# Two-layer block with RWKV, attention, convolution branches and feed-forward

A Trainium2 kernel in Tile, and a series of changes to it. Each change is traced through the code, then its result is given.

The kernel runs two layers, each with RWKV, attention and convolution branches that are merged, normalised and followed by a feed-forward block. `wload` brings weight blocks into SBUF and splits them into high and low F32R halves on ScalarE and on VectorE or GpSimd, and `mm3` accumulates three matmuls per block in a PSUM bank. `feature` mixes each projection with its two neighbours and stores it in `feat_d`; `rwkv_half` loads it back, and its `stage1` and `stage2` form decays, keys and chunk matrices for four head pairs in two directions. Tiles of one tag share a fixed number of slots, and the tile framework derives the semaphore waits from which instructions write and read each SBUF, PSUM or DRAM tile.

## The kernel

This version passes the check below. Parts that the changes do not touch are left out, as marked.

~~~python
from contextlib import ExitStack, contextmanager
import numpy as np
import concourse.bass as bass
import concourse.tile as tile
from concourse import mybir
from concourse._compat import with_exitstack
F32 = mybir.dt.float32
F32R = mybir.dt.float32r
ACTF = mybir.ActivationFunctionType
ALU = mybir.AluOpType
AX = mybir.AxisListType
PSUM = bass.MemoryType.PSUM
DRAM = bass.MemoryType.DRAM
D = 1024
T = 512
HT = 256
NL = 2
DFF = 2816
KF = DFF // 128
HEADS = 8
C = 64
CEXP = float(np.exp(-0.5))
ALPHA = float((2.0 * NL) ** 0.25)
LN_EPS = 1e-5
RMS_EPS = 1e-6
GN_EPS = 64e-5
SM_SCALE = float(96.0 ** -0.5)
_VEC = [("q_norm", 3), ("kv_norm", 2), ("conv_w", 12), ("rw_mu", 15), ("rw_w0", 8), ("rw_a0", 8), ("rw_k_k", 4),
        ("rw_k_a", 4), ("rw_r_k", 4), ("rw_gn_g", 4), ("rw_gn_b", 4), ("mod_b", 48), ("ln1_g", 8), ("ln1_b", 8),
        ("ln2_g", 8), ("ln2_b", 8)]
VOFF = {}
# ... lines 32 to 35 left out
NV = _o
M_CQ, M_CKV, M_KR, M_RW, M_CH, M_CB, M_CC, M_GT = 0, 3, 5, 6, 21, 25, 29, 33
R_WD, R_AD, R_K, R_R, R_V, R_GD = 0, 1, 2, 6, 10, 14
NM_IN = 57
M_START = 4
N_EARLY = (24, 24)
N_CONV = (2, 1)
BC = 4
X_AT = 0
N_FFN = 10
N_LN1 = (2, 7)
LATE_AT = (2, 4, 6, 8)
MG = 2
CP = 6
CONV_AT = (20, 4)
WO_EARLY = (2, 0)
MODS = ((((0, 2), (0, 3), (0, 4), (0, 5), (1, 0)), ((1, 1), (1, 2))), (((1, 3), (1, 4)), ((1, 5),)))
FLUSH = (30, 30)
DV = 0
ZS = 0
UB = 1
U3 = (1, 0)
VB = 1
END_D = 832
SHARE = ((3, 3, 0), (3, 5, 0))
@with_exitstack
def body(ctx: ExitStack, tc: tile.TileContext, A: dict, out: bass.AP, dbg=None, upto=None):
    nc = tc.nc
    pe, act, dve, pool, sp = nc.tensor, nc.scalar, nc.vector, nc.gpsimd, nc.sync
    cst = ctx.enter_context(tc.tile_pool(name="cst", bufs=1))
    ring = ctx.enter_context(tc.tile_pool(name="ring", bufs=3))
    xmp = ctx.enter_context(tc.tile_pool(name="xmp", bufs=1))
    psg = ctx.enter_context(tc.tile_pool(name="psg", bufs=2, space=PSUM))
    psp = [None]
    drp = ctx.enter_context(tc.tile_pool(name="drp", bufs=1, space=DRAM))
    extra = [0, 0]
    def pg():
        if extra[0]:
            extra[1] = (extra[1] + 1) % (extra[0] + 2)
            if extra[1] < extra[0]:
                return psp[0].tile([128, 512], F32, tag="x", name="pg", bufs=extra[0])
        return psg.tile([128, 512], F32, tag="g", name="pg")
    def pr(tag, bufs=1):
        return psp[0].tile([128, 512], F32, tag=tag, name="p_" + tag, bufs=bufs)
    @contextmanager
    def banks(name, lent=0):
        with tc.tile_pool(name=name, bufs=1, space=PSUM, reuse_waits="tile") as p:
            psp[0] = p
            extra[0] = lent
            yield
            psp[0] = None
            extra[0] = 0
    def ct(name, shape, dt=F32):
        return cst.tile(shape, dt, name=name, tag=name)
    def tap(name, ap):
        if dbg is not None and name in dbg:
            sp.dma_start(out=dbg[name], in_=ap)
    ident = ct("ident", [128, 128])
    ones = ct("ones", [128, 128])
    bones = ct("bones", [128, 128])
    mask = ct("mask", [128, 320])
    sel = ct("sel", [128, 128])
    sv = ct("sv", [128, NL, NV])
    mhalf = ct("mhalf", [128, 1])
    cvec = ct("cvec", [128, 8, 2])
    cs = ct("cs", [128, CP + 256])
    pick = ct("pick", [128, 8])
    ssq = ct("ssq", [128, 5, 4])
    rsd = ct("rsd", [128, 8])
    modT = [ct(f"modT{l}", [128, 6, 8, 2]) for l in range(NL)]
    hv = [ct(f"hv{l}", [128, 24]) for l in range(NL)]
    modA = ct("modA", [128, 8, 2])
    modB = ct("modB", [128, 8, 2])
    sp.dma_start(out=cvec, in_=A["cvec"])
    sp.dma_start(out=ident, in_=A["ident"])
    sp.dma_start(out=sv, in_=A["sv"])
    pool.memset(mhalf, -0.5)
    pool.memset(cs, 0.0)
    act.activation(out=cs[:, CP:].rearrange("p (k c) -> p k c", c=32)[:, :, 0:2], in_=cvec, func=ACTF.Silu)
    def col(l, name, i=0):
        o = VOFF[name] + i
        return sv[:, l, o:o + 1]
    for l in range(NL):
        w0 = VOFF["rw_w0"]
        dve.tensor_scalar(out=sv[:, l, w0:w0 + 16], in0=sv[:, l, w0:w0 + 16], scalar1=0.5, scalar2=None, op0=ALU.mult)
        ka = VOFF["rw_k_a"]
        dve.tensor_scalar(out=hv[l][:, 0:4], in0=sv[:, l, ka:ka + 4], scalar1=-0.5, scalar2=1.0, op0=ALU.mult,
                          op1=ALU.add)
        dve.tensor_scalar(out=sv[:, l, ka:ka + 4], in0=sv[:, l, ka:ka + 4], scalar1=0.5, scalar2=None, op0=ALU.mult)
        mu = VOFF["rw_mu"]
        dve.tensor_scalar(out=hv[l][:, 4:19], in0=sv[:, l, mu:mu + 15], scalar1=-1.0, scalar2=1.0, op0=ALU.mult,
                          op1=ALU.add)
        dve.tensor_scalar(out=sv[:, l, mu:mu + 15], in0=sv[:, l, mu:mu + 15], scalar1=0.5, scalar2=None, op0=ALU.mult)
    def dt_(name, shape):
        return drp.tile(shape, F32, name=name, tag=name)
    feat_d = [[dt_(f"feat{l}_{m}", [128, T]) for m in range(15)] for l in range(NL)]
# ... lines 132 to 136 left out
    br_d = [[[dt_(f"br{l}_{b}_{h}", [128, T]) for h in range(4)] for b in range(3)] for l in range(NL)]
    res_d = [[dt_(f"res{s}_{t}", [128, D]) for t in range(4)] for s in range(3)]
    modr_d = [dt_(f"modr{l}", [6, 2, D]) for l in range(NL)]
    cnt, share = [0], [3]
    def wload(src, shape, pl=None, tag=None, nb=None, to=None):
        w, n = shape[-1], int(np.prod(shape[1:]))
        raw = ring.tile([128, 1024], F32, tag="raw", name="raw", bufs=3)
        sp.dma_start(out=raw[:, :n].rearrange("p (a b) -> p a b", b=w), in_=src)
        his, los = [], []
        for i, o in enumerate(range(0, n, 512)):
            m = min(512, n - o)
            if to:
                hi, lo = (t[:, o:o + m] for t in to)
            else:
                p = pl or ring
                hi = p.tile([128, 512], F32R, tag=tag or "hi", name="hi", bufs=nb or 4)[:, 0:m]
                lo = p.tile([128, 512], F32R, tag=tag or "lo", name="lo", bufs=nb or 4)[:, 0:m]
            r = raw[:, o:o + m]
            cnt[0] += 1
            e = pool if share[0] and cnt[0] % share[0] == 0 else dve
            act.copy(out=hi, in_=r)
            e.tensor_tensor(out=lo, in0=r, in1=hi.bitcast(F32), op=ALU.subtract)
            his.append(hi)
            los.append(lo)
        def part(ts):
            return lambda k: ts[k * w // 512][:, k * w % 512:k * w % 512 + w]
        return part(his), part(los)
    def mm3(ps, wh, wl, xh, xl, first, last):
        pe.matmul(ps, wh, xh, start=first, stop=False, skip_group_check=True)
        pe.matmul(ps, wh, xl, start=False, stop=False, skip_group_check=True)
        pe.matmul(ps, wl, xh, start=False, stop=last, skip_group_check=True)
    def split(src, hi, lo, scale=None):
        if scale is None:
            act.copy(out=hi, in_=src)
            dve.tensor_tensor(out=lo, in0=src, in1=hi.bitcast(F32), op=ALU.subtract)
        else:
            act.mul(out=hi, in_=src, mul=scale)
            dve.scalar_tensor_tensor(out=lo, in0=src, scalar=scale, in1=hi.bitcast(F32), op0=ALU.mult,
                                     op1=ALU.subtract)
    def mod(ps, l, i, kk, j, pl=None):
        raw = (pl or ring).tile([128, 8, 128], F32, tag="raw", name="raw", bufs=8 if pl else 3)
        sp.dma_start(out=raw, in_=A["modw"][l, 8 * i + kk])
        for k in range(8):
            o = CP + 32 * k - 2 * j
            pe.matmul(ps[32 * (k % 4):32 * (k % 4) + 32, 0:128], cs[:, o:o + 32], raw[:, k],
                      start=(j == 0 and k < 4), stop=(k >= 4), skip_group_check=True)
    def mod_out(ps, n):
        row = cst.tile([128, 128], F32, tag="modrow", name="modrow", bufs=1)
        act.copy(out=row, in_=ps[:, 0:128])
        pe.matmul(ps[:, 128:128 + 2 * n], row, pick[:, 0:2 * n], start=True, stop=True)
        return ps[:, 128:128 + 2 * n].rearrange("p (j z) -> p j z", z=2)
    def mod_bias(l, i, k0, n):
        b = VOFF["mod_b"] + 8 * i + k0
        return sv[:, l, b:b + n].unsqueeze(2).to_broadcast([128, n, 2])
    def mod_rows(l, i, bank=None):
        pt = (bank or pg)()
        pe.transpose(pt[0:16, 0:128], modT[l][:, i].rearrange("p a z -> p (a z)"), ident)
        row = cst.tile([128, 128], F32, tag="modrow", name="modrow", bufs=1)[0:16]
        act.copy(out=row, in_=pt[0:16, 0:128])
        sp.dma_start(out=modr_d[l][i].rearrange("z (a p) -> a z p", p=128), in_=row)
    def mod_list(todo, bank=None):
        for l, i in todo:
            for k0 in range(0, 8, MG):
                ps = []
                for j in range(MG):
                    def f(l=l, i=i, k0=k0, j=j, ps=ps):
                        if j == 0:
                            ps.append((bank or pg)())
                        mod(ps[0], l, i, k0 + j, j)
                        if j == MG - 1:
                            dve.tensor_tensor(out=modT[l][:, i, k0:k0 + MG], in0=mod_out(ps[0], MG),
                                              in1=mod_bias(l, i, k0, MG), op=ALU.add)
# ... lines 209 to 211 left out
    def mod_cols(l, sub):
        sh, sc = modT[l][:, 3 * sub], modT[l][:, 3 * sub + 1]
        dve.tensor_scalar(out=modA, in0=sc, scalar1=1.0, scalar2=None, op0=ALU.add)
        ll, nm = (l, "ln1") if sub else (l - 1, "ln2")
        g = sv[:, ll, VOFF[nm + "_g"]:VOFF[nm + "_g"] + 8].unsqueeze(2).to_broadcast([128, 8, 2])
        b = sv[:, ll, VOFF[nm + "_b"]:VOFF[nm + "_b"] + 8].unsqueeze(2).to_broadcast([128, 8, 2])
        dve.tensor_tensor(out=modB, in0=modA, in1=b, op=ALU.mult)
        dve.tensor_tensor(out=modB, in0=modB, in1=sh, op=ALU.add)
        dve.tensor_tensor(out=modA, in0=modA, in1=g, op=ALU.mult)
# ... lines 221 to 235 left out
    def new_xm():
        return (xmp.tile([128, 8, T], F32R, tag="xh", name="xh"), xmp.tile([128, 8, T], F32R, tag="xl", name="xl"))
    def pow_mhalf(out_, in_, n):
        e = mhalf[0:out_.shape[0]]
        for _ in out_.shape[2:]:
            e = e.unsqueeze(2)
        e = e.to_broadcast(list(out_.shape))
        pool.tensor_tensor(out=out_, in0=in_, in1=e, op=ALU.pow)
    def bcast_rows(src, stg):
        t = stg.tile([128, D], F32, tag="bc", name="bc", bufs=BC)
        act.dma_start(out=t, in_=src.partition_broadcast(128))
        return t
    def residual(z, acc, gz, xr, stg):
        st = stg.tile([128, 2, 6], F32, tag="st", name="st", bufs=2)
# ... lines 250 to 254 left out
        mv = stg.tile([128, 2], F32, tag="mv", name="mv", bufs=2)
        dve.bn_aggr(out=mv, in_=st)
        rs = stg.tile([128, 3], F32, tag="rs", name="rs", bufs=2)
# ... lines 258 to 260 left out
    def post(l, sub, accs, stg, dst, res_in, res_out):
# ... lines 262 to 266 left out
        def res_load(tt):
            xrs[tt] = stg.tile([128, D], F32, tag="xr", name="xr", bufs=2)
            sp.dma_start(out=xrs[tt], in_=res_in(tt))
# ... lines 270 to 278 left out
        def end(tt):
# ... lines 280 to 282 left out
            zt = stg.tile([128, D], F32, tag="zt", name="zt", bufs=2)
            mv, rs = residual(zt, accs[tt], gz[1], xr, stg)
            xo = stg.tile([128, D], F32, tag="xfo", name="xo", bufs=2)
# ... lines 286 to 298 left out
        def one(tt):
# ... lines 300 to 305 left out
            zt = stg.tile([128, D], F32, tag="zt", name="zt", bufs=2)
            mv, rs = residual(zt, accs[tt], gz[z], xr, stg)
            xf = stg.tile([128, 8, 128], F32, tag="xfo", name="xf", bufs=2)
            for h in range(2):
                s = slice(h * 512, (h + 1) * 512)
                dve.tensor_scalar(out=zt[:, s], in0=zt[:, s], scalar1=mv[:, 0:1], scalar2=rs[:, 1:2], op0=ALU.subtract,
                                  op1=ALU.mult)
                to_fm(zt, tt, h, xf, dst)
            xo = stg.tile([128, D], F32, tag="xfo", name="xo", bufs=2)
            pool.tensor_tensor(out=xo, in0=zt, in1=gb, op=ALU.mult)
            pool.tensor_tensor(out=xo, in0=xo, in1=bb, op=ALU.add)
            if res_out(tt) is not None:
                sp.dma_start(out=res_out(tt), in_=xo)
        return end if last else one
    def gemm_in(l, m, xh, xl, c0, c1):
        wh, wl = wload(A["win"][l, m], [128, 8, 128])
        ps = pg()
        for k in range(8):
            mm3(ps[:, c0:c1], wh(k), wl(k), xh[:, k, c0:c1], xl[:, k, c0:c1], k == 0, k == 7)
        return ps
    def seg(a):
        return a.rearrange("p (s t) -> p s t", t=HT)
    def layer(l, xh=None, xl=None, pre=()):
# ... lines 329 to 334 left out
        def mod_step(n=1):
            for _ in range(n):
                f = next(mods, None)
                if f:
                    f()
        mix = ExitStack()
        with ExitStack() as rws:
            cp = rws.enter_context(tc.tile_pool(name=f"cv{l}", reuse_waits="tile", bufs=4, side="right"))
            def stage(name):
                return cp.tile([128, 2, HT + 2], F32, tag="sg", name=name)
            def rt(name, shape, dt=F32, bufs=1):
                return rp.tile(shape, dt, tag=name, name=name, bufs=bufs)
            def feature(m, ps):
                lat_only = last and (R_R <= m < R_V or m == R_GD)
                a = 1 if lat_only else 0
                pp = stage("pp")
                (dve if DV and l and m < R_K + 4 else pool).memset(pp[:, a:2, 0:HT + 2:HT + 1], 0.0)
                act.copy(out=pp[:, a:2, 1:HT + 1], in_=seg(ps)[:, a:2])
                nb = stage("nb")
                n_ = nb[:, a:2, 0:HT]
                pool.tensor_tensor(out=n_, in0=pp[:, a:2, 0:HT], in1=pp[:, a:2, 2:HT + 2], op=ALU.add)
                act.mul(out=pp[:, a:2, 1:HT + 1], in_=pp[:, a:2, 1:HT + 1], mul=hv[l][:, 4 + m:5 + m])
                dve.scalar_tensor_tensor(out=n_, in0=n_, scalar=col(l, "rw_mu", m), in1=pp[:, a:2, 1:HT + 1],
                                         op0=ALU.mult, op1=ALU.add)
                if m in (R_WD, R_GD):
                    act.activation(out=n_, in_=n_, func=ACTF.Tanh, scale=1.0 if m == R_WD else 0.5)
                if m == R_GD:
                    dve.tensor_scalar(out=n_, in0=n_, scalar1=0.5, scalar2=0.5, op0=ALU.mult, op1=ALU.add)
                sp.dma_start(out=seg(feat_d[l][m])[:, a:2], in_=n_)
                if last and R_K <= m < R_K + 4:
                    norms(l, rt, n_, stage("k2")[:, :, 0:HT], m - R_K, nst)
                if last and R_V <= m < R_GD:
                    by_token(m, n_, stage("vo").rearrange("p s t -> p (s t)")[:, 0:T])
            def by_token(m, v, o):
                pt = pr(f"c{m % 2}")
                for tt in range(4):
                    pe.transpose(pt[:, tt * 128:(tt + 1) * 128], v[:, tt // 2, (tt % 2) * 128:(tt % 2 + 1) * 128], ident)
                act.copy(out=o, in_=pt)
                c = slice((m - R_V) * 128, (m - R_V + 1) * 128)
                sp.dma_start(out=vtm_d[l][:, c].rearrange("(a p) c -> p a c", p=128),
                             in_=o.rearrange("p (a c) -> p a c", c=128))
# ... lines 376 to 378 left out
                m0 = M_START
            rp = rws.enter_context(tc.tile_pool(name=f"rw{l}", reuse_waits="tile", bufs=1))
            for n, w, bufs in (("kf", HT, 2), ("kk", HT, 2), ("rr", HT, 2), ("tw", HT, 2), ("ta", HT, 2), ("di", HT, 2),
                               ("bp", HT, 2), ("FM", 512, 2), ("fd", HT, 1),
                               ("lw", HT, 1 if U3[l] else 2), ("iv", 256, 1)) + ((("tms", 512, 2),) if last else (("pad", 2560, 1),)):
                rt(n, [128, w], bufs=bufs)
            if U3[l]:
# ... lines 386 to 390 left out
            mix.enter_context(banks(f"psm{l}", 0 if last else 1))
            late_f = [R_R, R_R + 1, R_R + 2, R_R + 3, R_GD] if last else []
            def feat_gemm(m):
                feature(m, pre[m - R_K] if 0 <= m - R_K < len(pre) else gemm_in(l, M_RW + m, xh, xl, HT if m in late_f else 0, T))
            order = [m for m in range(m0, 15) if m not in late_f]
            if last:
                order = order[R_K:R_K + 4] + order[:R_K] + order[R_K + 4:]
            n0 = order.index(R_WD if last else R_K + 4)
            for n, m in enumerate(order):
                feat_gemm(m)
                if n == n0 and not last:
                    for hp in range(4):
                        k_ = stage("kn")[:, :, 0:HT]
# ... lines 404 to 407 left out
            S = [None, None]
# ... lines 409 to 446 left out
            def gate(i):
                ps = gemm_in(l, M_GT + i, xh, xl, q0, T)
                gt = stage("gt")
                act.activation(out=gt[:, s0:2, 0:HT], in_=seg(ps)[:, s0:2], func=ACTF.Tanh, scale=0.5)
                sp.dma_start(out=seg(gate_d[l][i])[:, s0:2], in_=gt[:, s0:2, 0:HT])
# ... lines 452 to 486 left out
        gp = mid.enter_context(tc.tile_pool(name=f"mg{l}", reuse_waits="tile", bufs=1, side="right"))
        brt = [[gp.tile([128, 2, T], F32R, tag="bra", name="bra", bufs=4) for h in range(4)] if b == 0 else None
               for b in range(3)]
        acc, mg = [], {}
        def branch(b):
            if not acc:
                acc.extend(gp.tile([128, T], F32, tag="acc", name="acc", bufs=8) for m in range(8))
            if b:
                brt[b] = []
                for h in range(4):
                    t = gp.tile([128, T], F32, tag="gts", name="brs", bufs=3)
                    sp.dma_start(out=t[:, q0:T], in_=br_d[l][b][h][:, q0:T])
                    hl = gp.tile([128, 2, T], F32R, tag="br", name="br", bufs=4)
# ... lines 500 to 503 left out
        def merge(bi, b, m2):
            br = brt[b]
            wh, wl = wload(A["wo"][l, b, m2], [128, 4, 256])
            for j in range(2):
                m = 2 * m2 + j
                gt = gp.tile([128, T], F32, tag="gts", name="gts", bufs=3)
# ... lines 510 to 520 left out
        def early(n):
            for m2 in range(n):
                if m2 == 0:
                    branch(1)
                merge(0, 1, m2)
        with tc.tile_pool(name=f"att{l}", reuse_waits="tile", bufs=1) as ap:
            def at(name, shape, dt=F32, bufs=1):
                return ap.tile(shape, dt, tag=name, name=name, bufs=bufs)
            def t2(name, tag="t2", bufs=5):
                return ap.tile([128, T], F32, tag=tag, name=name, bufs=bufs)
# ... lines 531 to 559 left out
            qT = xmp.tile([128, HEADS, T], F32, tag="xh", name="qT")[0:96]
            kT = xmp.tile([128, HEADS, T], F32, tag="xl", name="kT")[0:96]
            def rotate(dst, ps, lat_only):
                if not lat_only:
                    act.copy(out=dst[64:96, 0:HT], in_=ps[64:96, 0:HT])
                t1 = at("rot", [128, HT])
                dve.tensor_tensor(out=t1[64:96], in0=ps[96:128, HT:T], in1=rope[96:128], op=ALU.mult)
                dve.tensor_tensor(out=dst[64:96, HT:T], in0=ps[64:96, HT:T], in1=rope[64:96], op=ALU.mult)
                pool.tensor_tensor(out=dst[64:96, HT:T], in0=dst[64:96, HT:T], in1=t1[64:96], op=ALU.add)
# ... lines 569 to 626 left out
        s4p = ff.enter_context(tc.tile_pool(name=f"s4{l}", reuse_waits="tile", bufs=16))
        def s4(name, shape, dt=F32):
            return s4p.tile(shape, dt, tag="s4", name=name)
# ... lines 630 to 636 left out
        for k in range(8):
            raw = ring.tile([128, 1024], F32, tag="raw", name="raw", bufs=3)
# ... lines 639 to 645 left out
        with ff, tc.tile_pool(name=f"ff{l}", reuse_waits="tile", bufs=1) as fp, banks(f"psf{l}"):
            x2 = [fp.tile([128, 8, T], F32R, tag=t, name=t, bufs=1) for t in ("x2h", "x2l")]
            accs = {}
            for t, w, n in (("st", 12, 2), ("mv", 2, 2), ("rs", 3, 2), ("zt", D, 2), ("xfo", D, 2), ("bc", D, BC), ("xr", D, 2)):
                fp.tile([128, w], F32, tag=t, name=t, bufs=n)
            def pf():
                return pr("f", 6)
            def res1(tt):
                return A["xall"][tt * 128:(tt + 1) * 128] if l == 0 else res_d[1][tt]
            def x2_out(tt, part):
                return x2[part][:, :, tt * 128:(tt + 1) * 128]
            def staged(fin, one, src, xs):
# ... lines 658 to 663 left out
                for s in [slice(0, HT), slice(HT, T)] if src else []:
                    for i, w in enumerate(src):
                        if s.start == 0:
                            got.append((wload(w, [128, 8, 128]), pg()))
                        (wh, wl), ps = got[i]
                        for k in range(8):
                            mm3(ps[:, s], wh(k), wl(k), xs[0][:, k, s], xs[1][:, k, s], k == 0, k == 7)
                return [ps for _, ps in got]
            def wout(tt):
                t_ = slice(tt * 128, (tt + 1) * 128)
                bk = pg if tt == tts[0] else pf
                accs[tt] = [bk(), bk()]
                for h in range(2):
                    for k in range(8):
                        mm3(accs[tt][h], mgh[:, k, t_], mgl[:, k, t_], wo[h][k][:, 0], wo[h][k][:, 1], k == 0, k == 7)
            mods = mod_list(MODS[l][1], pg if l else pf)
            one = post(l, 0, accs, fp, x2_out, res1, lambda tt: res_d[0 if l == 0 else 2][tt])
            pw0 = staged(wout, one, () if l else (A["w13"][l, 0], A["w13"][l, KF]), x2)
            mod_step(N_LN1[l])
            hx = new_xm()
            hh = []
            for m in range(KF):
                pw = pw0 if m == 0 else []
                for i in range(len(pw), 2):
                    wh, wl = wload(A["w13"][l, i * KF + m], [128, 8, 128])
                    ps = pf()
                    for k in range(8):
                        mm3(ps[:, q0:T], wh(k), wl(k), x2[0][:, k, q0:T], x2[1][:, k, q0:T], k == 0, k == 7)
                    pw.append(ps)
                su = fp.tile([128, T], F32, tag="xr", name="su", bufs=2)
                act.activation(out=su[:, q0:T], in_=pw[0][:, q0:T], func=ACTF.Silu)
                dve.tensor_tensor(out=su[:, q0:T], in0=su[:, q0:T], in1=pw[1][:, q0:T], op=ALU.mult)
                if m < 8:
# ... lines 697 to 700 left out
                split(su[:, q0:T], hl[0][:, q0:T], hl[1][:, q0:T])
                hh.append(hl)
                if m < N_FFN:
                    mod_step()
            accs = {tt: [bk(), bk()] for tt, bk in zip(tts, (pg, pf, pf, pf) if l == 0 else (pf, pf))}
            late = [fp.tile([128, 4, 1024], F32R, tag=t, name="late", bufs=1) for t in ("x2h", "x2l")]
            G = 5
            ws = {}
            def ffn2(tt, k, hs=(0, 1)):
                t_ = slice(tt * 128, (tt + 1) * 128)
                for h in hs:
                    s = slice(h * 512, (h + 1) * 512)
                    mm3(accs[tt][h], hh[k][0][:, t_], hh[k][1][:, t_], ws[k][0](h), ws[k][1](h), k == 0,
                        k == KF - 1)
            def w2load(k):
                j = k - (KF - 4)
                ws[k] = wload(A["ffn_w2"][l, k * 128:(k + 1) * 128].rearrange("p (h c) -> p h c", h=2), [128, 2, 512],
                              to=(late[0][:, j], late[1][:, j]) if j >= 0 else None)
            for k in range(KF - 4):
                w2load(k)
                if k < KF - G:
                    for tt in tts:
                        ffn2(tt, k)
                if k == FLUSH[l]:
                    mod_step(100)
                if k in LATE_AT:
                    w2load(KF - 4 + LATE_AT.index(k))
            def w2(tt):
                for hs in ((0,), (1,)):
                    for k in range(KF - G, KF):
                        ffn2(tt, k, hs)
            if last:
                one = post(l, 1, accs, fp, None, lambda tt: res_d[2][tt], lambda tt: out[(tt - 2) * 128:(tt - 1) * 128])
                staged(w2, one, (), None)
                return None
            nxt = new_xm()
            def nx_out(tt, part):
                return nxt[part][:, :, tt * 128:(tt + 1) * 128]
            one = post(l, 1, accs, fp, nx_out, lambda tt: res_d[0][tt], lambda tt: res_d[1][tt])
            pre = staged(w2, one, (A["win"][1, M_RW + R_K], A["win"][1, M_RW + R_K + 1]), nxt)
            mod_step(100)
        return nxt[0], nxt[1], pre
    def norms(l, rt, k_, sq, hp, st):
        act.activation(out=sq, in_=k_, func=ACTF.Square, scale=col(l, "rw_k_k", hp))
        if hp == 0:
            st["sum"] = pr("y")
# ... lines 747 to 756 left out
    def norms_t(rn, rt):
        prt = pr("y")
        for t in range(4):
            pe.transpose(prt[:, t * 128:(t + 1) * 128], rn[:, t].rearrange("p h e -> p (h e)"), ident)
        rnT = rt("rnT", [128, T])
        dve.tensor_copy(out=rnT, in_=prt)
        return rnT
    def rwkv_half(l, half, last, rt, S, rnT):
        read = not (last and half == 0)
        h0 = half * HT
        ncol = 128 if read else 64
        fd = feat_d[l]
        def fload(m, name, bufs):
            t = rt(name, [128, HT], bufs=bufs)
            sp.dma_start(out=t, in_=fd[m][:, h0:h0 + HT])
            return t
        if U3[l]:
            wa = rt("wa", [128, 2, 2, HT], F32R)
            for i, m in enumerate((R_WD, R_AD)):
                split(fload(m, "tw", 2), wa[:, i, 0], wa[:, i, 1])
        else:
            wa = [fload(R_WD, "twd", 1), fload(R_AD, "ad", 1)]
        sfx = "" if read else "a"
        AR = [rt(f"AR{z}{sfx}", [128, 2, 4, 4, ncol]) for z in range(2)]
        LB = rt(f"LB{sfx}", [128, 2, 4, 4, ncol])
        if not last:
            TM = [rt(f"TM{z}", [128, 4, 4, 128]) for z in range(2)]
        PC = rt("PC", [128, 2, 4, 4], bufs=2)
        again = rt("fd", [128, HT])
        pool.memset(again, 1.0)
        pool.memset(again[:, 0:HT:C], 0.0)
        def v4(a):
            return a.rearrange("p (j t) -> p j t", t=C)
        kks = {}
        def stage1(hp, z):
            if z == 0:
                kf = fload(R_K + hp, "kf", 2)
                pb = pr("u" if last else "c1")
                pe.matmul(pb[:, 0:HT], sel[32 * hp:32 * hp + 2], rnT[32 * hp:32 * hp + 2, h0:h0 + HT], start=True, stop=True)
                kk = rt("kk", [128, HT], bufs=2)
                dve.scalar_tensor_tensor(out=kk, in0=kf, scalar=col(l, "rw_k_k", hp), in1=pb[:, 0:HT], op0=ALU.mult,
                                         op1=ALU.mult)
                up = rt("lw", [128, 2, 128], bufs=1 if U3[l] else 2)
                for i, n in enumerate(("rw_w_up", "rw_a_up")):
                    sp.dma_start(out=up[:, i],
                                 in_=A[n][l].rearrange("z k n -> (z k) n")[:, hp * 128:(hp + 1) * 128])
                if U3[l]:
                    uhl = rt("uhl", [128, 2, 2, 128], F32R, UB)
                    act.copy(out=uhl[:, 0], in_=up)
                    pool.tensor_tensor(out=uhl[:, 1], in0=up, in1=uhl[:, 0].bitcast(F32), op=ALU.subtract)
                    up = uhl
                kks[hp] = (kf, kk, fload(R_R + hp, "rr", 2) if read else None, up)
            kf, kk, rr, up = kks[hp]
            rv = (lambda a: a) if z == 0 else (lambda a: a[:, ::-1])
            zz = slice(64 * z, 64 * z + 64)
            pu = pr("u" if last else f"c{z}")
            for i in range(2):
                o = pu[:, i * HT:(i + 1) * HT]
                if U3[l]:
                    mm3(o, up[zz, 0, i], up[zz, 1, i], wa[zz, i, 0], wa[zz, i, 1], True, True)
                else:
                    pe.matmul(o, up[zz, i], wa[i][zz], start=True, stop=True)
            tw = rt("tw", [128, HT], bufs=2)
            act.activation(out=tw, in_=rv(pu[:, 0:HT]), func=ACTF.Tanh, scale=0.5,
                           bias=col(l, "rw_w0", 4 * z + hp))
            ta = rt("ta", [128, HT], bufs=2)
            act.activation(out=ta, in_=rv(pu[:, HT:T]), func=ACTF.Tanh, scale=0.5,
                           bias=col(l, "rw_a0", 4 * z + hp))
            pool.tensor_scalar(out=tw, in0=tw, scalar1=1.0, scalar2=None, op0=ALU.add)
            dve.tensor_tensor_scan(out=tw, data0=again, data1=tw, initial=0.0, op0=ALU.mult, op1=ALU.add)
            di = rt("di", [128, HT], bufs=2)
            P, Pi = tw, di
            act.activation(out=Pi, in_=tw, func=ACTF.Exp, scale=0.5 * CEXP)
            act.activation(out=P, in_=tw, func=ACTF.Exp, scale=-0.5 * CEXP)
            pool.tensor_copy(out=PC[:, z, :, hp], in_=P[:, C - 1:HT:C])
            bp = rt("bp", [128, HT], bufs=2)
            dve.scalar_tensor_tensor(out=bp, in0=ta, scalar=1.0, in1=rv(kk), op0=ALU.add, op1=ALU.mult)
            act.activation(out=ta, in_=ta, func=ACTF.Identity, scale=col(l, "rw_k_a", hp),
                           bias=hv[l][:, hp:hp + 1])
            pool.tensor_tensor(out=ta, in0=ta, in1=rv(kf), op=ALU.mult)
            return P, Pi, bp, ta, rv(kk), rr
        def stage2(hp, z, P, Pi, bp, ta, kkr, rr):
            FM = rt("FM", [128, 4, 128], bufs=2)
            dve.scalar_tensor_tensor(out=FM[:, :, 64:128], in0=v4(bp), scalar=0.5, in1=v4(Pi), op0=ALU.mult, op1=ALU.mult)
            act.copy(out=FM[0:64, :, 0:64], in_=FM[0:64, :, 64:128])
            for e in (1, 0):
                r = slice(64 * e, 64 * e + 64)
                k0 = 64 - 64 * e
                P4 = v4(P[r])
                rc = (lambda a: v4(a)) if z == 0 else (lambda a: v4(a)[:, :, ::-1])
                pool.tensor_tensor(out=FM[r, :, k0:k0 + 64], in0=rc(ta[r]), in1=rc(Pi[r]), op=ALU.mult)
                al = AR[z][r, e, hp]
                dve.tensor_tensor(out=al[:, :, 1:64], in0=v4(kkr[r])[:, :, 1:64], in1=P4[:, :, 0:63], op=ALU.mult)
                act.copy(out=al[:, :, 0:1], in_=v4(kkr[r])[:, :, 0:1])
                if read:
                    if z == 0:
                        pool.tensor_tensor(out=al[:, :, 64:128], in0=v4(rr[r]), in1=P4, op=ALU.mult)
                    else:
                        pool.tensor_tensor(out=al[:, :, 64:128], in0=v4(rr[r])[:, ::-1, :], in1=P4[:, :, ::-1],
                                           op=ALU.mult)
            for e in range(2):
                r = slice(64 * e, 64 * e + 64)
                o = slice(64 - 64 * e, 128 - 64 * e)
                ps = pr("G", 2)
                for j in range(4):
                    pe.matmul(ps[:, j * 128:j * 128 + ncol], FM[r, j], AR[z][r, e, hp, j, 0:ncol], start=True, stop=True)
                p4 = ps.rearrange("p (j t) -> p j t", t=128)
                act.copy(out=LB[64 * e:64 * e + 32, z, hp, :, 0:64], in_=p4[64 * e:64 * e + 32, :, 0:64])
                ro = slice(64 * e + 32, 64 * e + 64)
                act.copy(out=LB[ro, z, hp, :, 0:32], in_=p4[ro, :, 32:64])
                if read:
                    dve.tensor_tensor(out=LB[r, z, hp, :, 64:128], in0=p4[r, :, 64:128],
                                      in1=mask[r, 64 + 192 * z:128 + 192 * z].unsqueeze(1).to_broadcast([64, 4, 64]), op=ALU.mult)
                dve.tensor_tensor(out=AR[z][o, e, hp, :, 0:ncol], in0=p4[o, :, 0:ncol],
                                  in1=mask[o, 128 * z:128 * z + ncol].unsqueeze(1).to_broadcast([64, 4, ncol]), op=ALU.mult)
            ps = pr("G", 2) if last else pr("y")
            for j in range(4):
                pe.transpose(ps[:, j * 128:(j + 1) * 128], FM[:, j], ident)
            tm = rt("tms", [128, 4, 128], bufs=2) if last else TM[z][:, hp]
            act.copy(out=tm, in_=ps.rearrange("p (j t) -> p j t", t=128))
            if last:
                sp.dma_start(out=tm_d[half][z][:, :, hp * 128:(hp + 1) * 128].rearrange("j p t -> p j t"), in_=tm)
        units = [(hp, z) for hp in range(4) for z in range(2)]
        nxt = stage1(*units[0])
        for n, u in enumerate(units):
            cur = nxt
            if n + 1 < len(units):
                nxt = stage1(*units[n + 1])
            stage2(*u, *cur)
        yield
        LBv = LB.rearrange("p z h j t -> p (z h j) t")
        Gd = rt("sq", [128, 32, 32], bufs=2)
# ... lines 889 to 1018 left out
        def fload(m, name, bufs):
            t = at(name, [128, HT], bufs=bufs)
            sp.dma_start(out=t, in_=fd[m][:, h0:h0 + HT])
            return t
# ... lines 1023 to 1066 left out
    def start(feature):
        xh, xl = new_xm()
        with tc.tile_pool(name="ini", bufs=1, reuse_waits="tile") as ip, banks("psi"):
            xts = []
            def x_load(h):
                xt = ip.tile([128, 4, 512], F32, tag="x0", name="x0", bufs=2)
                (sp if h else act).dma_start(out=xt, in_=A["xall"].rearrange("(t p) c -> p t c", p=128)[:, :, h * 512:(h + 1) * 512])
                xts.append(xt)
# ... lines 1075 to 1077 left out
            for k in range(8):
# ... lines 1079 to 1088 left out
                xf = ip.tile([128, T], F32, tag="xf", name="xf", bufs=3)
# ... lines 1090 to 1112 left out
def pack(inputs):
    f = {k: np.asarray(v) for k, v in inputs.items()}
    A = {}
# ... lines 1116 to 1151 left out
    A["mask"] = np.tile(mk, (2, 1)).astype(np.float32)
# ... lines 1153 to 1156 left out
    A["pick"] = np.tile(np.eye(32, 8), (4, 1)).astype(np.float32)
# ... lines 1158 to 1163 left out
def kernel(**inputs):
# ... lines 1165 to 1170 left out
    for name, a in pack(inputs).items():
        arrays[f"in_{name}_dram"] = a
        A[name] = nc.dram_tensor(f"in_{name}_dram", a.shape, _mybir.dt.from_np(a.dtype), kind="ExternalInput").ap()
    o = nc.dram_tensor("out_0_dram", (HT, D), F32, kind="ExternalOutput").ap()
# ... lines 1175 to 1179 left out
~~~

## The check

Each version is built for the chip and then run in the instruction-level simulator with its race detector on. The run must end, and the outputs must be finite and agree with the reference within bounds. A version can fail by a data race (a PSUM bank conflict among them), a semaphore race, a deadlock, NaN or inf, wrong values, a read of memory that it has not written, or a refusal by the build. The simulator fills memory that was never written with NaN and refuses most reads of bytes that still belong to an earlier tile. Tile gives a tile its slot at its first write; tiles of one tag take their slots in the order in which the code first writes them, while other ready work may be reordered; a deadlock over slots is found when the kernel is built.

## Change 1, to the kernel above

~~~diff
--- before.py
+++ after.py
@@ -58,6 +58,8 @@
 VB = 1
 END_D = 832
 SHARE = ((3, 3, 0), (3, 5, 0))
+N_AHEAD = 35
+AHEAD_W13, AHEAD_W2 = 1.0, 1.0
 @with_exitstack
 def body(ctx: ExitStack, tc: tile.TileContext, A: dict, out: bass.AP, dbg=None, upto=None):
     nc = tc.nc
@@ -137,6 +139,7 @@
     br_d = [[[dt_(f"br{l}_{b}_{h}", [128, T]) for h in range(4)] for b in range(3)] for l in range(NL)]
     res_d = [[dt_(f"res{s}_{t}", [128, D]) for t in range(4)] for s in range(3)]
     modr_d = [dt_(f"modr{l}", [6, 2, D]) for l in range(NL)]
+    win_d = {}
     cnt, share = [0], [3]
     def wload(src, shape, pl=None, tag=None, nb=None, to=None):
         w, n = shape[-1], int(np.prod(shape[1:]))
@@ -161,6 +164,34 @@
         def part(ts):
             return lambda k: ts[k * w // 512][:, k * w % 512:k * w % 512 + w]
         return part(his), part(los)
+    def wready(m):
+        his, los = [], []
+        for o in (0, 512):
+            for i, (n, ts) in enumerate((("hi", his), ("lo", los))):
+                t = ring.tile([128, 512], F32R, tag=n, name=n, bufs=4)
+                sp.dma_start(out=t.bitcast(F32), in_=win_d[m][i][:, o:o + 512])
+                ts.append(t)
+        def part(ts):
+            return lambda k: ts[k // 4][:, k % 4 * 128:k % 4 * 128 + 128]
+        return part(his), part(los)
+    def ahead_list(pl):
+        rw = [R_K + 2, R_K + 3, R_WD, R_AD] + [R_V + i for i in range(4)] + [R_R + i for i in range(4)] + [R_GD]
+        order = [M_RW + m for m in rw] + [M_CQ + i for i in range(6)] + [M_GT + 8 + i for i in range(CONV_AT[1])]
+        order += [a + i for i in range(4) for a in (M_CH, M_CC, M_CB)]
+        order += [M_GT + i for i in list(range(8 + CONV_AT[1], 24)) + list(range(8))]
+        for m in order[:N_AHEAD]:
+            def f(m=m):
+                raw = pl.tile([128, 1024], F32, tag="zt", name="wraw", bufs=2)
+                sp.dma_start(out=raw.rearrange("p (a b) -> p a b", b=128), in_=A["win"][1, m])
+                hi = pl.tile([128, 1024], F32R, tag="xfo", name="whi", bufs=2)
+                lo = pl.tile([128, 1024], F32R, tag="bc", name="wlo", bufs=BC)
+                for s in (slice(0, 512), slice(512, 1024)):
+                    act.copy(out=hi[:, s], in_=raw[:, s])
+                    pool.tensor_tensor(out=lo[:, s], in0=raw[:, s], in1=hi[:, s].bitcast(F32), op=ALU.subtract)
+                win_d[m] = [drp.tile([128, 1024], F32, name=f"win{m}_{i}", tag=f"win{m}_{i}") for i in range(2)]
+                sp.dma_start(out=win_d[m][0], in_=hi.bitcast(F32))
+                sp.dma_start(out=win_d[m][1], in_=lo.bitcast(F32))
+            yield f
     def mm3(ps, wh, wl, xh, xl, first, last):
         pe.matmul(ps, wh, xh, start=first, stop=False, skip_group_check=True)
         pe.matmul(ps, wh, xl, start=False, stop=False, skip_group_check=True)
@@ -318,7 +349,7 @@
                 sp.dma_start(out=res_out(tt), in_=xo)
         return end if last else one
     def gemm_in(l, m, xh, xl, c0, c1):
-        wh, wl = wload(A["win"][l, m], [128, 8, 128])
+        wh, wl = wready(m) if l and m in win_d else wload(A["win"][l, m], [128, 8, 128])
         ps = pg()
         for k in range(8):
             mm3(ps[:, c0:c1], wh(k), wl(k), xh[:, k, c0:c1], xl[:, k, c0:c1], k == 0, k == 7)
@@ -682,6 +713,14 @@
             mod_step(N_LN1[l])
             hx = new_xm()
             hh = []
+            ahead, due = ahead_list(fp) if l == 0 else iter(()), [0.0]
+            def ahead_step(n):
+                due[0] += n
+                while due[0] >= 1.0:
+                    due[0] -= 1.0
+                    f = next(ahead, None)
+                    if f:
+                        f()
             for m in range(KF):
                 pw = pw0 if m == 0 else []
                 for i in range(len(pw), 2):
@@ -702,6 +741,7 @@
                 hh.append(hl)
                 if m < N_FFN:
                     mod_step()
+                ahead_step(AHEAD_W13)
             accs = {tt: [bk(), bk()] for tt, bk in zip(tts, (pg, pf, pf, pf) if l == 0 else (pf, pf))}
             late = [fp.tile([128, 4, 1024], F32R, tag=t, name="late", bufs=1) for t in ("x2h", "x2l")]
             G = 5
@@ -721,6 +761,7 @@
                 if k < KF - G:
                     for tt in tts:
                         ffn2(tt, k)
+                ahead_step(AHEAD_W2)
                 if k == FLUSH[l]:
                     mod_step(100)
                 if k in LATE_AT:
~~~

During layer 0's FFN, the change splits up to 35 of layer 1's `win` blocks into DRAM tiles in `win_d`, and `gemm_in` loads those through `wready`. Two things are to be checked: whether the tiles added under `zt`, `xfo` and `bc` always get slots beside those of `post`, and whether `wready` returns the same halves as `wload`, fully stored before they are read.

`fp` requests `zt` and `xfo` with 2 buffers and `bc` with `BC` = 4, all `D` = 1,024 columns; `wraw`, `whi` and `wlo` are 1,024 four-byte columns, so no slot grows. The first `one` goes to `staged(wout, one, ...)` above both loops, and `post(l, 1, ...)` stands below them. Each `f` writes and last reads its three tiles within itself. Every slot is freed by work earlier in the code, so no wait points forward.

The loops make 22 + 18 = 40 calls for 35 blocks. `f` repeats `wload`: the same view of `A["win"][1, m]`, `act.copy` for the high half, a subtract for the low. With `w` = 128, `ts[k // 4]` at `k % 4 * 128` is `wload`'s index. The `bitcast(F32)` views keep each transfer a plain copy.

Stores and loads share `sp`, which does not order them (the Trainium skill, "DMA: Bandwidth & Descriptors"). But `win_d` holds `drp` tiles, each with its own tag, whose accesses are tracked, so each load waits for its store's completion semaphore.

Verdict: it passes the check.

Result: the version passed the check.

## Change 2, to the kernel above

~~~diff
--- before.py
+++ after.py
@@ -818,10 +818,10 @@
                     pe.matmul(o, up[zz, i], wa[i][zz], start=True, stop=True)
             tw = rt("tw", [128, HT], bufs=2)
             act.activation(out=tw, in_=rv(pu[:, 0:HT]), func=ACTF.Tanh, scale=0.5,
-                           bias=col(l, "rw_w0", 4 * z + hp))
+                           bias=hv[l][:, 4 * z + hp:4 * z + hp + 1])
             ta = rt("ta", [128, HT], bufs=2)
             act.activation(out=ta, in_=rv(pu[:, HT:T]), func=ACTF.Tanh, scale=0.5,
-                           bias=col(l, "rw_a0", 4 * z + hp))
+                           bias=hv[l][:, 8 + 4 * z + hp:8 + 4 * z + hp + 1])
             pool.tensor_scalar(out=tw, in0=tw, scalar1=1.0, scalar2=None, op0=ALU.add)
             dve.tensor_tensor_scan(out=tw, data0=again, data1=tw, initial=0.0, op0=ALU.mult, op1=ALU.add)
             di = rt("di", [128, HT], bufs=2)
@@ -831,8 +831,8 @@
             pool.tensor_copy(out=PC[:, z, :, hp], in_=P[:, C - 1:HT:C])
             bp = rt("bp", [128, HT], bufs=2)
             dve.scalar_tensor_tensor(out=bp, in0=ta, scalar=1.0, in1=rv(kk), op0=ALU.add, op1=ALU.mult)
-            act.activation(out=ta, in_=ta, func=ACTF.Identity, scale=col(l, "rw_k_a", hp),
-                           bias=hv[l][:, hp:hp + 1])
+            act.activation(out=ta, in_=ta, func=ACTF.Identity, scale=hv[l][:, 16 + hp:17 + hp],
+                           bias=hv[l][:, 20 + hp:21 + hp])
             pool.tensor_tensor(out=ta, in0=ta, in1=rv(kf), op=ALU.mult)
             return P, Pi, bp, ta, rv(kk), rr
         def stage2(hp, z, P, Pi, bp, ta, kkr, rr):
~~~

The change makes the two Tanh activations and the Identity activation in `stage1` take their per-partition scale and bias columns from `hv[l]`. Two things are to be checked: whether columns 0 to 15 of `hv[l]` hold the halved `rw_w0` and `rw_a0`, and whether columns 16 to 23 are written, with the scale and bias that `rw_k_a` gives, before `stage1` reads them.

The setup loop writes `hv[l]`, a [128, 24] tile, twice: `hv[l][:, 0:4]` gets one minus half of `rw_k_a`, and `hv[l][:, 4:19]` gets one minus `rw_mu`. The halved `rw_w0` and `rw_a0` are written back into `sv`. Columns 0 to 15 therefore hold key biases and mix factors, and the two Tanh activations now add those. That is a fault in value only: these columns are written, so reading them stops nothing, and the damage would show when outputs are compared.

The Identity activation takes its scale from columns `16 + hp`, that is 16 to 19, and its bias from `20 + hp`, that is 20 to 23. The two setup writes end at column 18, so column 19 and all four bias columns lie beyond them.

The first unit is `hp` = 0, `z` = 0. Its scale, column 16, is a mix factor, but its bias is column 20 of layer 0's `hv`, which neither write reaches. The run stops at that read, before any output exists to be compared.

Verdict: it reads memory that it has not written, or goes out of bounds.

Result: the version read memory that it had not written, or went out of bounds.

~~~text
RuntimeError: Attempt to read data for sbuf tensor hv0_83 (id: 20) accessed memory that's uninitialized
~~~

## Change 3, on top of change 1

~~~diff
--- before.py
+++ after.py
@@ -741,7 +741,6 @@
                 hh.append(hl)
                 if m < N_FFN:
                     mod_step()
-                ahead_step(AHEAD_W13)
             accs = {tt: [bk(), bk()] for tt, bk in zip(tts, (pg, pf, pf, pf) if l == 0 else (pf, pf))}
             late = [fp.tile([128, 4, 1024], F32R, tag=t, name="late", bufs=1) for t in ("x2h", "x2l")]
             G = 5
~~~

The change removes the `ahead_step(AHEAD_W13)` call from the first FFN loop, leaving only the calls in the `ffn_w2` loop to split layer 1's blocks ahead. Two things are to be checked: whether `gemm_in` takes `wready` only for blocks whose `win_d` tiles were written, and whether the `zt`, `xfo` and `bc` tiles of the remaining calls get slots before the second `post` needs them.

`f` enters `win_d[m]` and issues both stores in the same call. The remaining `ahead_step(AHEAD_W2)` stands in `for k in range(KF - 4)`, so it runs 18 times and `due` reaches 1.0 each time. Eighteen blocks get entries: the thirteen `M_RW` blocks and `M_CQ` + 0 to 4. The other 17 of `N_AHEAD` = 35 get no key. `gemm_in` tests `m in win_d` while layer 1 is laid out, after layer 0's loop, and a missing key takes `wload` from `A["win"]`. Every `wready` therefore loads tiles that have stores before them.

Each call takes one `zt` slot of 2, one `xfo` of 2 and one `bc` of 4. `wraw` is last read by the subtracts, and `whi` and `wlo` by the stores, all inside the same `f`. The third call's `wraw` waits for the first call's copies and subtracts, which are all earlier work.

The first `one` is used by `staged(wout, one, ...)` above, and `post(l, 1, ...)` follows the loop. Its tiles wait on copies, subtracts and stores that need nothing later, so no circle of slots can form.

Verdict: it passes the check.

Result: the version passed the check.

## Change 4, to the kernel above

~~~diff
--- before.py
+++ after.py
@@ -100,6 +100,7 @@
     cvec = ct("cvec", [128, 8, 2])
     cs = ct("cs", [128, CP + 256])
     pick = ct("pick", [128, 8])
+    ebias = ct("ebias", [128, 2])
     ssq = ct("ssq", [128, 5, 4])
     rsd = ct("rsd", [128, 8])
     modT = [ct(f"modT{l}", [128, 6, 8, 2]) for l in range(NL)]
@@ -111,21 +112,19 @@
     sp.dma_start(out=sv, in_=A["sv"])
     pool.memset(mhalf, -0.5)
     pool.memset(cs, 0.0)
+    pool.memset(ebias[:, 0:1], -0.5 * CEXP)
+    pool.memset(ebias[:, 1:2], 0.5 * CEXP)
     act.activation(out=cs[:, CP:].rearrange("p (k c) -> p k c", c=32)[:, :, 0:2], in_=cvec, func=ACTF.Silu)
     def col(l, name, i=0):
         o = VOFF[name] + i
         return sv[:, l, o:o + 1]
     for l in range(NL):
         w0 = VOFF["rw_w0"]
-        dve.tensor_scalar(out=sv[:, l, w0:w0 + 16], in0=sv[:, l, w0:w0 + 16], scalar1=0.5, scalar2=None, op0=ALU.mult)
+        dve.tensor_scalar(out=hv[l][:, 0:16], in0=sv[:, l, w0:w0 + 16], scalar1=0.5, scalar2=None, op0=ALU.mult)
         ka = VOFF["rw_k_a"]
-        dve.tensor_scalar(out=hv[l][:, 0:4], in0=sv[:, l, ka:ka + 4], scalar1=-0.5, scalar2=1.0, op0=ALU.mult,
+        dve.tensor_scalar(out=hv[l][:, 16:20], in0=sv[:, l, ka:ka + 4], scalar1=0.5, scalar2=None, op0=ALU.mult)
+        dve.tensor_scalar(out=hv[l][:, 20:24], in0=sv[:, l, ka:ka + 4], scalar1=-0.5, scalar2=1.0, op0=ALU.mult,
                           op1=ALU.add)
-        dve.tensor_scalar(out=sv[:, l, ka:ka + 4], in0=sv[:, l, ka:ka + 4], scalar1=0.5, scalar2=None, op0=ALU.mult)
-        mu = VOFF["rw_mu"]
-        dve.tensor_scalar(out=hv[l][:, 4:19], in0=sv[:, l, mu:mu + 15], scalar1=-1.0, scalar2=1.0, op0=ALU.mult,
-                          op1=ALU.add)
-        dve.tensor_scalar(out=sv[:, l, mu:mu + 15], in0=sv[:, l, mu:mu + 15], scalar1=0.5, scalar2=None, op0=ALU.mult)
     def dt_(name, shape):
         return drp.tile(shape, F32, name=name, tag=name)
     feat_d = [[dt_(f"feat{l}_{m}", [128, T]) for m in range(15)] for l in range(NL)]
@@ -353,7 +352,8 @@
                 nb = stage("nb")
                 n_ = nb[:, a:2, 0:HT]
                 pool.tensor_tensor(out=n_, in0=pp[:, a:2, 0:HT], in1=pp[:, a:2, 2:HT + 2], op=ALU.add)
-                act.mul(out=pp[:, a:2, 1:HT + 1], in_=pp[:, a:2, 1:HT + 1], mul=hv[l][:, 4 + m:5 + m])
+                dve.scalar_tensor_tensor(out=n_, in0=n_, scalar=0.5, in1=pp[:, a:2, 1:HT + 1], op0=ALU.mult,
+                                         op1=ALU.subtract)
                 dve.scalar_tensor_tensor(out=n_, in0=n_, scalar=col(l, "rw_mu", m), in1=pp[:, a:2, 1:HT + 1],
                                          op0=ALU.mult, op1=ALU.add)
                 if m in (R_WD, R_GD):
@@ -379,7 +379,7 @@
                 m0 = M_START
             rp = rws.enter_context(tc.tile_pool(name=f"rw{l}", reuse_waits="tile", bufs=1))
             for n, w, bufs in (("kf", HT, 2), ("kk", HT, 2), ("rr", HT, 2), ("tw", HT, 2), ("ta", HT, 2), ("di", HT, 2),
-                               ("bp", HT, 2), ("FM", 512, 2), ("fd", HT, 1),
+                               ("bp", HT, 2), ("FM", 512, 2), ("fd", HT, 1), ("fi", HT, 1),
                                ("lw", HT, 1 if U3[l] else 2), ("iv", 256, 1)) + ((("tms", 512, 2),) if last else (("pad", 2560, 1),)):
                 rt(n, [128, w], bufs=bufs)
             if U3[l]:
@@ -782,9 +782,10 @@
         if not last:
             TM = [rt(f"TM{z}", [128, 4, 4, 128]) for z in range(2)]
         PC = rt("PC", [128, 2, 4, 4], bufs=2)
-        again = rt("fd", [128, HT])
-        pool.memset(again, 1.0)
-        pool.memset(again[:, 0:HT:C], 0.0)
+        first = rt("fd", [128, HT])
+        firsti = rt("fi", [128, HT])
+        pool.memset(first, 0.0)
+        pool.memset(firsti, 3.0e38)
         def v4(a):
             return a.rearrange("p (j t) -> p j t", t=C)
         kks = {}
@@ -818,16 +819,18 @@
                     pe.matmul(o, up[zz, i], wa[i][zz], start=True, stop=True)
             tw = rt("tw", [128, HT], bufs=2)
             act.activation(out=tw, in_=rv(pu[:, 0:HT]), func=ACTF.Tanh, scale=0.5,
-                           bias=col(l, "rw_w0", 4 * z + hp))
+                           bias=hv[l][:, 4 * z + hp:4 * z + hp + 1])
             ta = rt("ta", [128, HT], bufs=2)
             act.activation(out=ta, in_=rv(pu[:, HT:T]), func=ACTF.Tanh, scale=0.5,
-                           bias=col(l, "rw_a0", 4 * z + hp))
-            pool.tensor_scalar(out=tw, in0=tw, scalar1=1.0, scalar2=None, op0=ALU.add)
-            dve.tensor_tensor_scan(out=tw, data0=again, data1=tw, initial=0.0, op0=ALU.mult, op1=ALU.add)
+                           bias=hv[l][:, 8 + 4 * z + hp:8 + 4 * z + hp + 1])
             di = rt("di", [128, HT], bufs=2)
+            act.activation(out=di, in_=tw, func=ACTF.Exp, scale=0.5 * CEXP, bias=ebias[:, 1:2])
+            act.activation(out=tw, in_=tw, func=ACTF.Exp, scale=-0.5 * CEXP, bias=ebias[:, 0:1])
+            pool.tensor_copy(out=first[:, 0:HT:C], in_=tw[:, 0:HT:C])
+            pool.tensor_copy(out=firsti[:, 0:HT:C], in_=di[:, 0:HT:C])
             P, Pi = tw, di
-            act.activation(out=Pi, in_=tw, func=ACTF.Exp, scale=0.5 * CEXP)
-            act.activation(out=P, in_=tw, func=ACTF.Exp, scale=-0.5 * CEXP)
+            dve.tensor_tensor_scan(out=P, data0=tw, data1=first, initial=1.0, op0=ALU.mult, op1=ALU.max)
+            dve.tensor_tensor_scan(out=Pi, data0=di, data1=firsti, initial=1.0, op0=ALU.mult, op1=ALU.min)
             pool.tensor_copy(out=PC[:, z, :, hp], in_=P[:, C - 1:HT:C])
             bp = rt("bp", [128, HT], bufs=2)
             dve.scalar_tensor_tensor(out=bp, in0=ta, scalar=1.0, in1=rv(kk), op0=ALU.add, op1=ALU.mult)
@@ -837,12 +840,12 @@
             return P, Pi, bp, ta, rv(kk), rr
         def stage2(hp, z, P, Pi, bp, ta, kkr, rr):
             FM = rt("FM", [128, 4, 128], bufs=2)
-            dve.scalar_tensor_tensor(out=FM[:, :, 64:128], in0=v4(bp), scalar=0.5, in1=v4(Pi), op0=ALU.mult, op1=ALU.mult)
-            act.copy(out=FM[0:64, :, 0:64], in_=FM[0:64, :, 64:128])
-            for e in (1, 0):
+            for e in range(2):
                 r = slice(64 * e, 64 * e + 64)
-                k0 = 64 - 64 * e
+                b0, k0 = (0, 64) if e == 0 else (64, 0)
                 P4 = v4(P[r])
+                dve.scalar_tensor_tensor(out=FM[r, :, b0:b0 + 64], in0=v4(bp[r]), scalar=0.5, in1=v4(Pi[r]),
+                                         op0=ALU.mult, op1=ALU.mult)
                 rc = (lambda a: v4(a)) if z == 0 else (lambda a: v4(a)[:, :, ::-1])
                 pool.tensor_tensor(out=FM[r, :, k0:k0 + 64], in0=rc(ta[r]), in1=rc(Pi[r]), op=ALU.mult)
                 al = AR[z][r, e, hp]
~~~

The change re-lays `hv`, drops the in-place scaling of `sv`, rewrites the mix in `feature`, forms decays by product scans, and writes `FM` per half. Two things are to be checked: whether the Identity activation on `ta` still reads the scale and bias derived from `rw_k_a`, and whether the scans with `first` and `firsti` restart at every chunk of `C` columns.

The setup loop now fills `hv[l]` with the halved `rw_w0` and `rw_a0` in columns 0 to 15, half of `rw_k_a` in 16 to 19, and one minus that half in 20 to 23; `sv` keeps its raw values. The Identity line is untouched: `scale=col(l, "rw_k_a", hp)` and `bias=hv[l][:, hp:hp + 1]`. With k for `rw_k_a` and t for the tanh in `ta`, the key factor should be 1 - 0.5k + 0.5kt. The line computes kt plus half of `rw_w0`. `ta` is then multiplied by `rv(kf)` and written into `FM` at `k0`, so the keys of every head pair are wrong. Both columns are written, so nothing halts the run.

`first` is 0 except at columns 0, 64, 128 and 192, where it holds that column's decay d. The running product is no more than 1, so `max` of d times it and d is d. `firsti` bounds factors of 1 or more in the same way with `min`. The scans restart correctly; the wrong keys spoil the output.

Verdict: it gives wrong values.

Result: the version gave wrong values.

~~~text
output 0 (1, 256, 1024): relative error 2.711e-01 (under 2e-2 is asked for); farthest at (0, 221, 136): -5.828039646148682 for 0.44721129536628723
~~~

## Change 5, to the kernel above

~~~diff
--- before.py
+++ after.py
@@ -836,12 +836,11 @@
             pool.tensor_tensor(out=ta, in0=ta, in1=rv(kf), op=ALU.mult)
             return P, Pi, bp, ta, rv(kk), rr
         def stage2(hp, z, P, Pi, bp, ta, kkr, rr):
-            FM = rt("FM", [128, 4, 128], bufs=2)
+            FM = rt("FM", [128, 4, 192], bufs=2)
             dve.scalar_tensor_tensor(out=FM[:, :, 64:128], in0=v4(bp), scalar=0.5, in1=v4(Pi), op0=ALU.mult, op1=ALU.mult)
-            act.copy(out=FM[0:64, :, 0:64], in_=FM[0:64, :, 64:128])
-            for e in (1, 0):
+            for e in range(2):
                 r = slice(64 * e, 64 * e + 64)
-                k0 = 64 - 64 * e
+                k0 = 128 if e == 0 else 0
                 P4 = v4(P[r])
                 rc = (lambda a: v4(a)) if z == 0 else (lambda a: v4(a)[:, :, ::-1])
                 pool.tensor_tensor(out=FM[r, :, k0:k0 + 64], in0=rc(ta[r]), in1=rc(Pi[r]), op=ALU.mult)
@@ -859,7 +858,7 @@
                 o = slice(64 - 64 * e, 128 - 64 * e)
                 ps = pr("G", 2)
                 for j in range(4):
-                    pe.matmul(ps[:, j * 128:j * 128 + ncol], FM[r, j], AR[z][r, e, hp, j, 0:ncol], start=True, stop=True)
+                    pe.matmul(ps[:, j * 128:j * 128 + ncol], FM[r, j, 64 - 64 * e:192 - 64 * e], AR[z][r, e, hp, j, 0:ncol], start=True, stop=True)
                 p4 = ps.rearrange("p (j t) -> p j t", t=128)
                 act.copy(out=LB[64 * e:64 * e + 32, z, hp, :, 0:64], in_=p4[64 * e:64 * e + 32, :, 0:64])
                 ro = slice(64 * e + 32, 64 * e + 64)
@@ -871,7 +870,9 @@
                                   in1=mask[o, 128 * z:128 * z + ncol].unsqueeze(1).to_broadcast([64, 4, ncol]), op=ALU.mult)
             ps = pr("G", 2) if last else pr("y")
             for j in range(4):
-                pe.transpose(ps[:, j * 128:(j + 1) * 128], FM[:, j], ident)
+                for e in range(2):
+                    r = slice(64 * e, 64 * e + 64)
+                    pe.transpose(ps[:, j * 128 + 64 * e:j * 128 + 64 * e + 64], FM[r, j, 64 - 64 * e:192 - 64 * e], ident[r, r])
             tm = rt("tms", [128, 4, 128], bufs=2) if last else TM[z][:, hp]
             act.copy(out=tm, in_=ps.rearrange("p (j t) -> p j t", t=128))
             if last:
~~~

The change widens `FM` to 192 columns per chunk, drops the copy between its halves, and reads each partition half through its own 128-column window. Two things are to be checked: whether the `FM` slots, reserved at 512 columns, hold the wider tile within SBUF, and whether the windowed matmuls and two-part transposes read only written columns and keep the operand order that `LB`, `AR` and `tm` expect.

A tag's slots take the size of its largest tile, so `FM` slots become 4 x 192 x 4 = 3,072 bytes instead of the 2,048 requested, and the wider tile stays inside its slot. That place does not decide.

On partitions 0 to 63, columns 64 to 127 and 128 to 191 are written; on 64 to 127, columns 0 to 63 and 64 to 127. The windows 64:192 and 0:128 cover just these, in the old order, and the `G` matmuls of each `e` have their own `ps`.

The transposes do not. In layer 0 `ps` is one `pr("y")` bank. For `j` = 0, `e` = 0 reads partitions 0 to 63 and `e` = 1 reads 64 to 127: two row tiles, each writing 64 columns on all 128 partitions of that bank. Both are PE instructions, and the second does not wait for the first to complete. The Trainium skill ("PSUM — Partial Sum Buffer") states that different row tiles cannot access one bank together and that software must order them. The second transpose can collide with the first, on a chip as well.

Verdict: it fails with a data race.

Result: the version failed with a data race.

~~~text
PsumBankConflict: PSUM bank conflict (core 0): PE WRITE(p_y_1380) and the earlier PE WRITE(p_y_1380) both use PSUM bank 3, partitions 0-31, and nothing orders them: the earlier instruction is PE instruction #579 and engine PE is only synchronized with PE instructions through #574. PSUM collision: two Tensor Engine matmuls from different row tiles (stationary operands at SBUF partitions 0 and 64, tiling mode 64x128) write the same PSUM bank quadrant (partitions 0-127 and 0-127) without ordering. The PE array runs different row tiles of one tiling mode concurrently; on trn2 this is NRT error 1004 (PSUM_COLLISION) at 4 or more fp32 columns per matmul and silently wrong sums at 1-2 columns. Order the two with a semaphore wait, or put them on different banks. (neuron-cc's scheduler fences such pairs, in a pass concourse does not run; Tile serializes the accesses to each PSUM bank.)
[cut]
~~~

## Change 6, to the kernel above

~~~diff
--- before.py
+++ after.py
@@ -100,6 +100,7 @@
     cvec = ct("cvec", [128, 8, 2])
     cs = ct("cs", [128, CP + 256])
     pick = ct("pick", [128, 8])
+    ebias = ct("ebias", [128, 2])
     ssq = ct("ssq", [128, 5, 4])
     rsd = ct("rsd", [128, 8])
     modT = [ct(f"modT{l}", [128, 6, 8, 2]) for l in range(NL)]
@@ -111,21 +112,19 @@
     sp.dma_start(out=sv, in_=A["sv"])
     pool.memset(mhalf, -0.5)
     pool.memset(cs, 0.0)
+    pool.memset(ebias[:, 0:1], -0.5 * CEXP)
+    pool.memset(ebias[:, 1:2], 0.5 * CEXP)
     act.activation(out=cs[:, CP:].rearrange("p (k c) -> p k c", c=32)[:, :, 0:2], in_=cvec, func=ACTF.Silu)
     def col(l, name, i=0):
         o = VOFF[name] + i
         return sv[:, l, o:o + 1]
     for l in range(NL):
         w0 = VOFF["rw_w0"]
-        dve.tensor_scalar(out=sv[:, l, w0:w0 + 16], in0=sv[:, l, w0:w0 + 16], scalar1=0.5, scalar2=None, op0=ALU.mult)
+        dve.tensor_scalar(out=hv[l][:, 0:16], in0=sv[:, l, w0:w0 + 16], scalar1=0.5, scalar2=None, op0=ALU.mult)
         ka = VOFF["rw_k_a"]
-        dve.tensor_scalar(out=hv[l][:, 0:4], in0=sv[:, l, ka:ka + 4], scalar1=-0.5, scalar2=1.0, op0=ALU.mult,
+        dve.tensor_scalar(out=hv[l][:, 16:20], in0=sv[:, l, ka:ka + 4], scalar1=0.5, scalar2=None, op0=ALU.mult)
+        dve.tensor_scalar(out=hv[l][:, 20:24], in0=sv[:, l, ka:ka + 4], scalar1=-0.5, scalar2=1.0, op0=ALU.mult,
                           op1=ALU.add)
-        dve.tensor_scalar(out=sv[:, l, ka:ka + 4], in0=sv[:, l, ka:ka + 4], scalar1=0.5, scalar2=None, op0=ALU.mult)
-        mu = VOFF["rw_mu"]
-        dve.tensor_scalar(out=hv[l][:, 4:19], in0=sv[:, l, mu:mu + 15], scalar1=-1.0, scalar2=1.0, op0=ALU.mult,
-                          op1=ALU.add)
-        dve.tensor_scalar(out=sv[:, l, mu:mu + 15], in0=sv[:, l, mu:mu + 15], scalar1=0.5, scalar2=None, op0=ALU.mult)
     def dt_(name, shape):
         return drp.tile(shape, F32, name=name, tag=name)
     feat_d = [[dt_(f"feat{l}_{m}", [128, T]) for m in range(15)] for l in range(NL)]
@@ -379,7 +378,7 @@
                 m0 = M_START
             rp = rws.enter_context(tc.tile_pool(name=f"rw{l}", reuse_waits="tile", bufs=1))
             for n, w, bufs in (("kf", HT, 2), ("kk", HT, 2), ("rr", HT, 2), ("tw", HT, 2), ("ta", HT, 2), ("di", HT, 2),
-                               ("bp", HT, 2), ("FM", 512, 2), ("fd", HT, 1),
+                               ("bp", HT, 2), ("FM", 512, 2), ("fd", HT, 1), ("fi", HT, 1),
                                ("lw", HT, 1 if U3[l] else 2), ("iv", 256, 1)) + ((("tms", 512, 2),) if last else (("pad", 2560, 1),)):
                 rt(n, [128, w], bufs=bufs)
             if U3[l]:
@@ -782,9 +781,10 @@
         if not last:
             TM = [rt(f"TM{z}", [128, 4, 4, 128]) for z in range(2)]
         PC = rt("PC", [128, 2, 4, 4], bufs=2)
-        again = rt("fd", [128, HT])
-        pool.memset(again, 1.0)
-        pool.memset(again[:, 0:HT:C], 0.0)
+        first = rt("fd", [128, HT])
+        firsti = rt("fi", [128, HT])
+        pool.memset(first, 0.0)
+        pool.memset(firsti, 3.0e38)
         def v4(a):
             return a.rearrange("p (j t) -> p j t", t=C)
         kks = {}
@@ -818,31 +818,33 @@
                     pe.matmul(o, up[zz, i], wa[i][zz], start=True, stop=True)
             tw = rt("tw", [128, HT], bufs=2)
             act.activation(out=tw, in_=rv(pu[:, 0:HT]), func=ACTF.Tanh, scale=0.5,
-                           bias=col(l, "rw_w0", 4 * z + hp))
+                           bias=hv[l][:, 4 * z + hp:4 * z + hp + 1])
             ta = rt("ta", [128, HT], bufs=2)
             act.activation(out=ta, in_=rv(pu[:, HT:T]), func=ACTF.Tanh, scale=0.5,
-                           bias=col(l, "rw_a0", 4 * z + hp))
-            pool.tensor_scalar(out=tw, in0=tw, scalar1=1.0, scalar2=None, op0=ALU.add)
-            dve.tensor_tensor_scan(out=tw, data0=again, data1=tw, initial=0.0, op0=ALU.mult, op1=ALU.add)
+                           bias=hv[l][:, 8 + 4 * z + hp:8 + 4 * z + hp + 1])
             di = rt("di", [128, HT], bufs=2)
+            act.activation(out=di, in_=tw, func=ACTF.Exp, scale=0.5 * CEXP, bias=ebias[:, 1:2])
+            act.activation(out=tw, in_=tw, func=ACTF.Exp, scale=-0.5 * CEXP, bias=ebias[:, 0:1])
+            pool.tensor_copy(out=first[:, 0:HT:C], in_=tw[:, 0:HT:C])
+            pool.tensor_copy(out=firsti[:, 0:HT:C], in_=di[:, 0:HT:C])
             P, Pi = tw, di
-            act.activation(out=Pi, in_=tw, func=ACTF.Exp, scale=0.5 * CEXP)
-            act.activation(out=P, in_=tw, func=ACTF.Exp, scale=-0.5 * CEXP)
+            dve.tensor_tensor_scan(out=P, data0=tw, data1=first, initial=1.0, op0=ALU.mult, op1=ALU.max)
+            dve.tensor_tensor_scan(out=Pi, data0=di, data1=firsti, initial=1.0, op0=ALU.mult, op1=ALU.min)
             pool.tensor_copy(out=PC[:, z, :, hp], in_=P[:, C - 1:HT:C])
             bp = rt("bp", [128, HT], bufs=2)
             dve.scalar_tensor_tensor(out=bp, in0=ta, scalar=1.0, in1=rv(kk), op0=ALU.add, op1=ALU.mult)
-            act.activation(out=ta, in_=ta, func=ACTF.Identity, scale=col(l, "rw_k_a", hp),
-                           bias=hv[l][:, hp:hp + 1])
+            act.activation(out=ta, in_=ta, func=ACTF.Identity, scale=hv[l][:, 16 + hp:17 + hp],
+                           bias=hv[l][:, 20 + hp:21 + hp])
             pool.tensor_tensor(out=ta, in0=ta, in1=rv(kf), op=ALU.mult)
             return P, Pi, bp, ta, rv(kk), rr
         def stage2(hp, z, P, Pi, bp, ta, kkr, rr):
             FM = rt("FM", [128, 4, 128], bufs=2)
-            dve.scalar_tensor_tensor(out=FM[:, :, 64:128], in0=v4(bp), scalar=0.5, in1=v4(Pi), op0=ALU.mult, op1=ALU.mult)
-            act.copy(out=FM[0:64, :, 0:64], in_=FM[0:64, :, 64:128])
-            for e in (1, 0):
+            for e in range(2):
                 r = slice(64 * e, 64 * e + 64)
-                k0 = 64 - 64 * e
+                b0, k0 = (0, 64) if e == 0 else (64, 0)
                 P4 = v4(P[r])
+                dve.scalar_tensor_tensor(out=FM[r, :, b0:b0 + 64], in0=v4(bp[r]), scalar=0.5, in1=v4(Pi[r]),
+                                         op0=ALU.mult, op1=ALU.mult)
                 rc = (lambda a: v4(a)) if z == 0 else (lambda a: v4(a)[:, :, ::-1])
                 pool.tensor_tensor(out=FM[r, :, k0:k0 + 64], in0=rc(ta[r]), in1=rc(Pi[r]), op=ALU.mult)
                 al = AR[z][r, e, hp]
~~~

The change re-lays `hv`, drops the in-place scaling of `sv`, points `stage1` at the new columns, forms decays by product scans, and writes `FM` per half. Two things are to be checked: whether the scans with `first` and `firsti` restart at every chunk of `C` columns, and whether the `hv` and `rw_mu` columns read in `feature` hold the factors its mix needs.

`first` is zero except at columns 0, 64, 128 and 192, where `pool.tensor_copy` puts that column's decay d. Decays are at most 1, so the running product never exceeds 1, and `max` of d times the product and d gives d. Elsewhere `max` with 0 changes nothing. `firsti` holds the inverse factor at the same columns and 3.0e38 elsewhere; the factors are at least 1, so `min` gives the factor itself. Both scans restart every `C` = 64 columns.

`feature` still runs `act.mul` with `mul=hv[l][:, 4 + m:5 + m]`, and its next line scales the neighbour sum by `col(l, "rw_mu", m)`. The mix needs 1 - mu on the centre and 0.5 mu on the sum. The setup loop now puts halved `rw_w0` in columns 4 to 7, halved `rw_a0` in 8 to 15 and half of `rw_k_a` in 16 to 18, and it no longer halves `rw_mu`.

So the centre of each feature is weighted by an unrelated parameter and the neighbours by twice their factor. Every column is written, so the run ends, and `feat_d` carries wrong features into the recurrence.

Verdict: it gives wrong values.

Result: the version gave wrong values.

~~~text
output 0 (1, 256, 1024): relative error 1.095e+00 (under 2e-2 is asked for); farthest at (0, 188, 415): -5.992481231689453 for 6.168880462646484
~~~
